# Start of the attention phase: clears of the padded query and gate rows moved to GpSimd, with gate split and weight split reordered around the first scores

A Trainium2 kernel in raw Bass, reviewed for correctness before it was run.

## The reference

~~~python
import math
import jax, jax.numpy as jnp
from jax import lax
import numpy as np
D_MODEL = 1024
BATCH = 1
SEQ = 1024
DEPTH = 2
PLE_DIM = 256
N_HEADS_DIFF = 4
DIFF_HEAD_DIM = 128
DIFF_HALF = DIFF_HEAD_DIM // 2
N_HEADS_FOX = 4
FOX_HEAD_DIM = 128
DIFF_W = N_HEADS_DIFF * DIFF_HEAD_DIM
FOX_W = N_HEADS_FOX * FOX_HEAD_DIM
MIX_W_EVEN = DIFF_W + FOX_W
EVEN_IN = 3 * DIFF_W + 3 * FOX_W + N_HEADS_FOX
Q_BLOCK = 128
GLA_HEADS = 4
GLA_DK = (D_MODEL // 2) // GLA_HEADS
GLA_DV = D_MODEL // GLA_HEADS
GLA_LOWRANK = 16
GLA_GATE_NORM = 16.0
GLA_CHUNK = 64
MIX_W_ODD = GLA_HEADS * GLA_DV
ODD_IN = 2 * GLA_HEADS * GLA_DK + 2 * GLA_HEADS * GLA_DV + GLA_LOWRANK
D_FF = 4 * D_MODEL
EPS = 1e-6
N_EVEN = (DEPTH + 1) // 2
N_ODD = DEPTH // 2
kernel_name = "hybrid_diff_fox_gla_trunk"
def rmsnorm(x, g):
    xf = x.astype(jnp.float32)
    y = xf * lax.rsqrt(jnp.mean(xf * xf, axis=-1, keepdims=True) + EPS)
    return (y * g.astype(jnp.float32)).astype(x.dtype)
def split_heads(t, n_heads):
    b, s, _ = t.shape
    return t.reshape(b, s, n_heads, -1).transpose(0, 2, 1, 3)
def merge_heads(t):
    b, h, s, d = t.shape
    return t.transpose(0, 2, 1, 3).reshape(b, s, h * d)
def split_cols(t, sizes):
    idx = [int(v) for v in np.cumsum(sizes)[:-1]]
    return jnp.split(t, idx, axis=-1)
def diff_attention(q, k, v, lam):
    b, h, s, _ = q.shape
    scale = DIFF_HALF ** -0.5
    q1, q2 = q[..., :DIFF_HALF] * scale, q[..., DIFF_HALF:] * scale
    k1, k2 = k[..., :DIFF_HALF], k[..., DIFF_HALF:]
    kpos = jnp.arange(s)
    def block(start):
        qb1 = lax.dynamic_slice_in_dim(q1, start, Q_BLOCK, axis=2)
        qb2 = lax.dynamic_slice_in_dim(q2, start, Q_BLOCK, axis=2)
        qpos = start + jnp.arange(Q_BLOCK)
        mask = kpos[None, :] <= qpos[:, None]
        s1 = jnp.einsum('bhqd,bhkd->bhqk', qb1, k1).astype(jnp.float32)
        s2 = jnp.einsum('bhqd,bhkd->bhqk', qb2, k2).astype(jnp.float32)
        a1 = jax.nn.softmax(jnp.where(mask, s1, -jnp.inf), axis=-1)
        a2 = jax.nn.softmax(jnp.where(mask, s2, -jnp.inf), axis=-1)
        w = (a1 - lam * a2).astype(v.dtype)
        return jnp.einsum('bhqk,bhkd->bhqd', w, v)
    out = lax.map(block, jnp.arange(s // Q_BLOCK) * Q_BLOCK)
    return out.transpose(1, 2, 0, 3, 4).reshape(b, h, s, -1)
def forgetting_attention(q, k, v, log_f):
    b, h, s, d = q.shape
    scale = d ** -0.5
    c = jnp.cumsum(log_f, axis=-1)
    kpos = jnp.arange(s)
    def block(start):
        qb = lax.dynamic_slice_in_dim(q, start, Q_BLOCK, axis=2)
        cb = lax.dynamic_slice_in_dim(c, start, Q_BLOCK, axis=2)
        qpos = start + jnp.arange(Q_BLOCK)
        mask = kpos[None, :] <= qpos[:, None]
        sc = jnp.einsum('bhqd,bhkd->bhqk', qb, k).astype(jnp.float32) * scale
        sc = sc + cb[..., :, None] - c[..., None, :]
        a = jax.nn.softmax(jnp.where(mask, sc, -jnp.inf), axis=-1)
        return jnp.einsum('bhqk,bhkd->bhqd', a.astype(v.dtype), v)
    out = lax.map(block, jnp.arange(s // Q_BLOCK) * Q_BLOCK)
    return out.transpose(1, 2, 0, 3, 4).reshape(b, h, s, d)
def gla_chunked(q, k, v, gk):
    b, h, s, dk = q.shape
    dv = v.shape[-1]
    L = GLA_CHUNK
    n = s // L
    def chunks(t):
        return t.reshape(b, h, n, L, t.shape[-1]).transpose(2, 0, 1, 3, 4)
    causal = jnp.arange(L)[:, None] >= jnp.arange(L)[None, :]
    def step(state, inp):
        qc, kc, vc, gc = inp
        bcum = jnp.cumsum(gc, axis=-2)
        o_inter = jnp.einsum('bhld,bhde->bhle', qc * jnp.exp(bcum), state)
        rel = bcum[:, :, :, None, :] - bcum[:, :, None, :, :]
        decay = jnp.exp(jnp.where(causal[:, :, None], rel, -jnp.inf))
        scores = jnp.einsum('bhid,bhjd,bhijd->bhij', qc, kc, decay)
        o_intra = jnp.einsum('bhij,bhjd->bhid', scores, vc)
        b_last = bcum[:, :, -1:, :]
        state = (jnp.exp(b_last[:, :, 0, :])[..., None] * state
                 + jnp.einsum('bhld,bhle->bhde', kc * jnp.exp(b_last - bcum), vc))
        return state, o_inter + o_intra
    s0 = jnp.zeros((b, h, dk, dv), jnp.float32)
    _, o = lax.scan(step, s0, (chunks(q), chunks(k), chunks(v), chunks(gk)))
    return o.transpose(1, 2, 0, 3, 4).reshape(b, h, s, dv)
def even_mixer(hn, w_in, b_f, lam_q1, lam_k1, lam_q2, lam_k2, g_sub, w_o, layer_idx):
    proj = hn @ w_in
    qa, ka, va, qb, kb, vb, fl = split_cols(
        proj, [DIFF_W, DIFF_W, DIFF_W, FOX_W, FOX_W, FOX_W, N_HEADS_FOX])
    lam_init = 0.8 - 0.6 * math.exp(-0.3 * layer_idx)
    f32 = jnp.float32
    lam = (jnp.exp(jnp.sum(lam_q1.astype(f32) * lam_k1.astype(f32)))
           - jnp.exp(jnp.sum(lam_q2.astype(f32) * lam_k2.astype(f32))) + lam_init)
    oa = diff_attention(split_heads(qa, N_HEADS_DIFF), split_heads(ka, N_HEADS_DIFF),
                        split_heads(va, N_HEADS_DIFF), lam)
    oa = rmsnorm(oa, g_sub) * (1.0 - lam_init)
    log_f = jax.nn.log_sigmoid((fl + b_f).astype(f32)).transpose(0, 2, 1)
    ob = forgetting_attention(split_heads(qb, N_HEADS_FOX), split_heads(kb, N_HEADS_FOX),
                              split_heads(vb, N_HEADS_FOX), log_f)
    o = jnp.concatenate([merge_heads(oa), merge_heads(ob).astype(oa.dtype)], axis=-1)
    return o @ w_o
def odd_mixer(hn, w_in, w_gk, b_gk, g_onorm, w_o):
    proj = hn @ w_in
    q, k, v, g, gl = split_cols(
        proj, [GLA_HEADS * GLA_DK, GLA_HEADS * GLA_DK, GLA_HEADS * GLA_DV,
               GLA_HEADS * GLA_DV, GLA_LOWRANK])
    f32 = jnp.float32
    gk = jax.nn.log_sigmoid((gl @ w_gk + b_gk).astype(f32)) / GLA_GATE_NORM
    o = gla_chunked(split_heads(q.astype(f32), GLA_HEADS) * (GLA_DK ** -0.5),
                    split_heads(k.astype(f32), GLA_HEADS),
                    split_heads(v.astype(f32), GLA_HEADS),
                    split_heads(gk, GLA_HEADS))
    o = rmsnorm(o, g_onorm).astype(hn.dtype)
    o = merge_heads(o) * jax.nn.silu(g)
    return o @ w_o
def mlp_sq_relu(hn, w_up, w_down):
    return jnp.square(jax.nn.relu(hn @ w_up)) @ w_down
def setup_inputs(seed: int = 0) -> dict:
    key = jax.random.key(seed)
    ks = jax.random.split(key, 32)
    def nrm(k, shape, scale):
        return jax.random.normal(k, shape, jnp.float32) * scale
    def gain(k, shape):
        return 1.0 + 0.02 * jax.random.normal(k, shape, jnp.float32)
    return {
        "x": nrm(ks[0], (BATCH, SEQ, D_MODEL), 1.0),
        "p": nrm(ks[1], (DEPTH, BATCH, SEQ, PLE_DIM), 1.0),
        "norm_mix": gain(ks[2], (DEPTH, D_MODEL)),
        "norm_mlp": gain(ks[3], (DEPTH, D_MODEL)),
        "norm_ple": gain(ks[4], (DEPTH, D_MODEL)),
        "norm_final": gain(ks[5], (D_MODEL,)),
        "even_w_in": nrm(ks[6], (N_EVEN, D_MODEL, EVEN_IN), D_MODEL ** -0.5),
        "even_b_f": jax.random.uniform(ks[7], (N_EVEN, N_HEADS_FOX), jnp.float32, 1.0, 4.0),
        "lam_q1": nrm(ks[8], (N_EVEN, DIFF_HALF), 0.1),
        "lam_k1": nrm(ks[9], (N_EVEN, DIFF_HALF), 0.1),
        "lam_q2": nrm(ks[10], (N_EVEN, DIFF_HALF), 0.1),
        "lam_k2": nrm(ks[11], (N_EVEN, DIFF_HALF), 0.1),
        "diff_subln": gain(ks[12], (N_EVEN, DIFF_HEAD_DIM)),
        "even_w_o": nrm(ks[13], (N_EVEN, MIX_W_EVEN, D_MODEL), MIX_W_EVEN ** -0.5),
        "odd_w_in": nrm(ks[14], (N_ODD, D_MODEL, ODD_IN), D_MODEL ** -0.5),
        "odd_w_gk": nrm(ks[15], (N_ODD, GLA_LOWRANK, GLA_HEADS * GLA_DK), GLA_LOWRANK ** -0.5),
        "odd_b_gk": nrm(ks[16], (N_ODD, GLA_HEADS * GLA_DK), 0.1),
        "gla_onorm": gain(ks[17], (N_ODD, GLA_DV)),
        "odd_w_o": nrm(ks[18], (N_ODD, MIX_W_ODD, D_MODEL), MIX_W_ODD ** -0.5),
        "w_up": nrm(ks[19], (DEPTH, D_MODEL, D_FF), D_MODEL ** -0.5),
        "w_down": nrm(ks[20], (DEPTH, D_FF, D_MODEL), D_FF ** -0.5),
        "w_ple_gate": nrm(ks[21], (DEPTH, D_MODEL, D_MODEL), D_MODEL ** -0.5),
        "w_ple_proj": nrm(ks[22], (DEPTH, PLE_DIM, D_MODEL), PLE_DIM ** -0.5),
    }
def reference(x, p, norm_mix, norm_mlp, norm_ple, norm_final,
              even_w_in, even_b_f, lam_q1, lam_k1, lam_q2, lam_k2, diff_subln, even_w_o,
              odd_w_in, odd_w_gk, odd_b_gk, gla_onorm, odd_w_o,
              w_up, w_down, w_ple_gate, w_ple_proj):
    h = x
    for i in range(DEPTH):
        j = i // 2
        hn = rmsnorm(h, norm_mix[i])
        if i % 2 == 0:
            h = h + even_mixer(hn, even_w_in[j], even_b_f[j], lam_q1[j], lam_k1[j],
                               lam_q2[j], lam_k2[j], diff_subln[j], even_w_o[j], i)
        else:
            h = h + odd_mixer(hn, odd_w_in[j], odd_w_gk[j], odd_b_gk[j],
                              gla_onorm[j], odd_w_o[j])
        h = h + mlp_sq_relu(rmsnorm(h, norm_mlp[i]), w_up[i], w_down[i])
        gate = jax.nn.sigmoid(rmsnorm(h, norm_ple[i]) @ w_ple_gate[i])
        h = h + gate * (p[i] @ w_ple_proj[i])
    return rmsnorm(h, norm_final)
_drawn_inputs = setup_inputs
def setup_inputs(seed=0):
    import zlib
    import numpy as np
    out = dict(_drawn_inputs(seed))
    spreads = {}
    factors = {'norm_ple': 49.634,
     'norm_final': 7.282,
     'lam_k1': 8.0,
     'lam_q2': 8.0,
     'diff_subln': 5.114,
     'odd_b_gk': 3.101,
     'gla_onorm': 30.901,
     'norm_mlp': 2.786}
    for name, (base, spread) in spreads.items():
        noise = np.random.default_rng([zlib.crc32(name.encode()), seed]).standard_normal(out[name].shape)
        drawn = base * np.exp(spread * noise) if base else spread * noise
        out[name] = __import__('jax').numpy.asarray(drawn.astype(out[name].dtype))
    for name, factor in factors.items():
        out[name] = (out[name] * factor).astype(out[name].dtype)
    return out
~~~

## The kernel before

This version passed the check below.

Parts that the change does not touch are left out, as marked.

~~~python
from contextlib import ExitStack
import concourse.bass as bass
from concourse import mybir
from concourse.alu_op_type import AluOpType as ALU
F32 = mybir.dt.float32
F32R = mybir.dt.float32r
I32 = mybir.dt.int32
ACT = mybir.ActivationFunctionType
AX = mybir.AxisListType.X
ds = bass.ds
P = 128
D = 1024
SEQ = 1024
KT = D // P
HALF = SEQ // 2
NQT = SEQ // P
FF = 4 * D
PAIRS = KT // 2
BLOCKS = 7
SUBS = FF // (2 * P)
UPS = SUBS
DOWN = ([(2, 0, 2), (3, 0, 2)] +
        [(q + 2 * h, 4 * c + 2 * h, 4) for c in range(4) for h in range(2) for q in range(2) if 4 * c + 2 * h < 14] +
        [(2, 14, 2), (3, 14, 2)])
TURNS = UPS + len(DOWN)
LAST = TURNS - 1
HEADS = 8
DIFF_HEADS = 4
FIRST_PRODUCTS = 16
GLA_HEADS = 4
DK = 128
DV = 256
LOWRANK = 16
LEVELS = 7
EPS = 1e-6
SIG_MIX1 = 2 * KT
SIG_GATE1 = SIG_MIX1 + 4 * GLA_HEADS
LAM_INIT = 0.8 - 0.6 * 1.0
MASKED = -1.0e30
LOW_ROW = 32
GATE_ROWS = LOW_ROW + DIFF_HEADS
SUB_LAG = DIFF_HEADS
O_ORDER = [0, 1, 2, 4, 5, 6, 3, 7]
PANELS_MIX = 1 + 3 * HEADS
PANELS_LAYER = PANELS_MIX + KT + 4 + KT
PANELS = 2 * PANELS_LAYER
LATE = 4
GROUPS_LATE = [(0, HALF), (HALF, HALF // 2), (HALF + HALF // 2, HALF // 2)]
LATE_UNITS = LATE * len(GROUPS_LATE)
FIRST_LATE = PANELS - LATE
LATE_SQUARES = 16 * 6 + 2 * (KT - LATE)
SCALED = {6: (0,), 7: (1, 2), 8: (3,), 9: (4,), 10: (5, 6), 11: (7,)}
ROOTED = {5: 0, 9: 1, 11: 2}
def late_tile(k):
    return (KT - LATE + k % LATE,) + GROUPS_LATE[k // LATE]
GROUPS = [1 if i < 4 else 2 for i in range(NQT)]
GROUPS_HEAD = sum(GROUPS)
# ... lines 58 to 65 left out
DIFF_SHARE = Share([4, 3] + [1, 2, 0, 1] + [1, 1, 0, 0] + [1, 0, 0, 1] * 2 + [1, 2, 3, 1] + [1, 1, 3, 1] +
                   [1, 1, 2, 1] + [8, 1, 3, 1], 6)
FOX_SHARE = Share([2, 1] + [1, 1, 0, 1] + [1, 1, 0, 2] * 2 + [1, 1, 0, 2] + [2, 1, 3, 1] * 3 + [2, 0, 3, 4], 6)
NO_SHARE = Share([0] * 34, 0)
WO_PLACES = {4 * i + 3: [i - 2] for i in range(2, NQT)}
WO_PLACES[4 * (NQT - 1) + 4] = [KT - 2]
GLA_SHARE = {n: Share(c, n) for n, c in {
# ... lines 73 to 75 left out
GATES = {8: 0, 12: 4, 6: 6}
# ... lines 77 to 126 left out
PLAN = [plan_layer(0), plan_layer(1)]
FOLD = [("A11", "B11", "A", True), ("S1", "T1", "D", True), ("A12", "B21", "A", False), ("S2", "T2", "B", True),
        ("S3", "T3", "E", True), ("S4", "B22", "D", False), ("A22", "T4", "E", True)]
W_BLOCK = [f[0] for f in FOLD]
X_BLOCK = [f[1] for f in FOLD]
A_RAW = {"A11": 0, "A12": 1, "A21": 2, "A22": 3}
S_PLACE = {"S2": "A11", "S3": "A21", "S4": "A12"}
S_COUNT = {"S1": 1, "S3": 2, "S2": 3, "S4": 4}
B_RAW = {"B11": 0, "B12": 1, "B21": 2, "B22": 3}
T_PLACE = {"T1": "B11", "T2": "B11", "T3": "B12", "T4": "B21"}
T_COUNT = {"T1": 1, "T3": 2, "T2": 3, "T4": 4}
FIRST_PAIRS = 3
UP_READS, DOWN_READS = 5, 7
RING = 4
AHEAD = 3
RAMP = {(15, 2): [(0, 0)], (15, 3): [(0, 1), (0, 2)], (15, 4): [(0, 3), (1, 0)], (15, 5): [(0, 4), (0, 5), (1, 1)],
# ... lines 143 to 145 left out
DEFERRED = [(0, 4)] + [(n, 0) for n in range(UPS + 4, TURNS, 2)]
# ... lines 147 to 158 left out
EARLY_TILES = {(LAST - 2, 4): 0, (LAST - 2, 6): 1}
WEIGHTS_FIRST = [(UPS - 1, 3)] + [(UPS, j) for j in range(3, BLOCKS)] + [(UPS + 1, j) for j in range(BLOCKS)]
FIRST_WEIGHTS = [(0, j) for j in range(4)]
TAKEN = [x for n in range(TURNS) for j in range(BLOCKS) for x in taken_in(n, j)]
assert sorted(TAKEN) == [(s, j) for s in range(SUBS) for j in range(BLOCKS)]
UP_EARLY = [(j, kk) for kk in range(4) for j in ((0, 1, 2, 3) if kk < 2 else (0, 1, 2))]
UP_LATE = [(3, 2), (3, 3)] + [(j, kk) for j in (4, 5, 6) for kk in range(4)]
UP_ORDER = UP_EARLY + UP_LATE
UP_LO = UP_ORDER
UP_T = ([(name, kk) for kk in range(2) for name in ("T1", "T2", "T3", "T4")] +
        [("T1", 2), ("T2", 2), ("T3", 2), ("T1", 3), ("T2", 3), ("T3", 3), ("T4", 2), ("T4", 3)])
TURN_READS = [UP_READS if n < UPS + PAIRS else DOWN_READS for n in range(TURNS)]
LAYER_READS = sum(TURN_READS)
COPIES = 2 * (UPS + PAIRS)
# ... lines 173 to 186 left out
def build_trunk(nc, x_t, p_t, panels, w_fl, folds, gains, b_f, lam_vec, g_sub, w_gk, b_gk, g_on, out_t):
    m_dram = nc.dram_tensor("level_masks", [P, 8 * P], F32, kind="Internal").ap()
    h_dram = nc.dram_tensor("h_spill", [KT, P, SEQ], F32, kind="Internal").ap()
    hid_dram = nc.dram_tensor("hidden", [SUBS, 4, P, HALF], F32, kind="Internal").ap()
    t_dram = nc.dram_tensor("hidden_sums", [FIRST_PAIRS, 4, P, HALF], F32, kind="Internal").ap()
    ctx = ExitStack()
    with ctx:
        def overlay(*groups):
            made = {}
            for group in groups[1:]:
                with ExitStack() as inner:
                    for name, shape, dt in group:
                        made[name] = inner.enter_context(nc.sbuf_tensor(name, shape, dt))
            for name, shape, dt in groups[0]:
                made[name] = ctx.enter_context(nc.sbuf_tensor(name, shape, dt))
            return made
        def sb(name, shape, dt=F32):
            return ctx.enter_context(nc.sbuf_tensor(name, shape, dt))
        def sem(name):
            return ctx.enter_context(nc.semaphore(name))
# ... lines 207 to 261 left out
        def fl_part(t, col):
            return t[:, 0, :, col:col + DIFF_HEADS]
        q_twice, q_rest, k_pair = (q_hi, q_lo), (q1_rest, q2_rest), (k_hi, k_lo)
        mask_r = sb("mask_r", [P, P], F32R)
        negones_r = sb("negones_r", [P, P], F32R)
# ... lines 267 to 274 left out
        QS = 0
        ONE, NEGLAM = 8, 9
        GSUB, BF, BGK, GON = 10, 11, 12, 16
        LAM1, LAM2 = 18, 19
        NEG, L, RL = 20, 24, 28
        C2 = 32
        SEL = 36
        EB = 40
        EPSC = 60
        MARK = 50
        gemm_ps = ctx.enter_context(nc.psum_tensor("gemm_ps", [P, 2, HALF], F32))
        s_ps = ctx.enter_context(nc.psum_tensor("s_ps", [P, 2, SEQ], F32))
        to_ps = ctx.enter_context(nc.psum_tensor("to_ps", [P, SEQ], F32))
        BANKS = [{"A": s_ps[:, 0, 0:HALF], "B": s_ps[:, 0, HALF:SEQ], "D": s_ps[:, 1, 0:HALF], "E": s_ps[:, 1, HALF:SEQ]},
                 {"A": gemm_ps[:, 0], "B": gemm_ps[:, 1], "D": to_ps[:, 0:HALF], "E": to_ps[:, HALF:SEQ]}]
        C12 = [zs[:, 0], zs[:, 1]]
        C22, C21, C11 = sumsq[:, 0], zt[:, 0], sumsq[:, 1]
        SUM_U2 = [zs[:, 0], sumsq[:, 0], zt[:, 1], rstd[:, 0:HALF]]
        SUM_P7 = [zs[:, 1], sumsq[:, 1], zt[:, 0], rstd[:, HALF:SEQ]]
        G_PART, T_PART = rstd[:, 0:HALF], rstd[:, HALF:SEQ]
        S1_PART = state[:].rearrange("p a n -> p (a n)")
        w_loaded = [sem("w_loaded0"), sem("w_loaded1")]
        w_hi_ready, w_lo_ready = sem("w_hi_ready"), sem("w_lo_ready")
        unit_ready, unit_free = sem("unit_ready"), sem("unit_free")
        x_hi_ready, x_lo_ready = sem("x_hi_ready"), sem("x_lo_ready")
        sq_ready, sq_added = sem("sq_ready"), sem("sq_added")
        norm_sum, norm_ms, norm_root = sem("norm_sum"), sem("norm_ms"), sem("norm_root")
        x_first = sem("x_first")
        x_loaded = [sem(f"x_loaded{o}") for o in range(KT)]
        gains_loaded, const_loaded, const_ready = sem("gains_loaded"), sem("const_loaded"), sem("const_ready")
        fl_cleared = sem("fl_cleared")
        gp_const, lam_exp, ph_ready = sem("gp_const"), sem("lam_exp"), sem("ph_ready")
        v_step, a_step, g_step = sem("v_step"), sem("a_step"), sem("g_step")
        qk_hi_ready, qk_lo_ready = sem("qk_hi_ready"), sem("qk_lo_ready")
        q_second_ready = sem("q_second_ready")
        vt_ready, v_hi_ready, v_lo_ready = sem("vt_ready"), sem("v_hi_ready"), sem("v_lo_ready")
        scores_ready, negmax_ready, exp_ready, w_ready = (sem("scores_ready"), sem("negmax_ready"),
                                                          sem("exp_ready"), sem("weights_ready"))
        coef_ready, scaled_ready = sem("coef_ready"), sem("scaled_ready")
        masks_stored, masks_loaded = sem("masks_stored"), sem("masks_loaded")
        tr_ready, tr_hi, tr_lo = sem("tr_ready"), sem("tr_hi"), sem("tr_lo")
        pv_ready, o_evacuated = sem("pv_ready"), sem("o_evacuated")
        sub_sq, sub_sum, sub_ms, sub_root, sub_done = (sem("sub_sq"), sem("sub_sum"), sem("sub_ms"),
# ... lines 318 to 607 left out
        def _(pe):
# ... lines 609 to 615 left out
            def norm_sums(n, out=s_ps[:, 0]):
                for half in range(2):
                    pe.wait_ge(sq_added, 16 * n + 15 + half)
                    nc.tensor.matmul(out[:, half_cols(half)], ones[:], sumsq[:, half], start=True,
                                     stop=True).then_inc(norm_sum, 1)
            def unit(p, half, hi, lo, x_base=None, k_order=range(KT), places=range(KT), half_major=False):
                s, u = p.parity, p.times(2) + half
# ... lines 623 to 658 left out
            def attention(hd, diff, share):
# ... lines 660 to 753 left out
                values(3)
            def gk_sums(hd, out=to_ps):
                pe.wait_ge(gk_w, hd.at(1))
                for half in range(2):
# ... lines 758 to 822 left out
            def rest_of_layer(layer):
# ... lines 824 to 869 left out
                for j, p in enumerate(st["ple"]):
                    if j == 3:
# ... lines 872 to 875 left out
                        panel(Idx(st["gate"] + 1), b_hi, b_lo)
                        norm_sums(st["norm"] + 2, to_ps)
                    s, half = p % 2, j // 2
                    pe.wait_ge(w_lo_ready, p + 1)
# ... lines 880 to 897 left out
            for k in range(KT):
                for p in range(2):
                    if k == 0:
                        pe.wait_ge(w_lo_ready, p + 1)
                    for half in range(2):
                        pe.wait_ge(x_lo_ready, 2 * k + half + 1)
                        out = gemm_ps[:, half] if p == 0 else to_ps[:, half_cols(half)]
                        if p == 0:
                            last = stacked(out, whi[:, p, k], a_hi[:, k, half_cols(half)],
# ... lines 907 to 912 left out
            norm_sums(st["norm"])
            pe.wait_ge(ph_ready, 1)
            for n, out in enumerate((s_ps[:, 1], gemm_ps[:].rearrange("p h n -> p (h n)"))):
                p = st["heads"] + 1 + n
                pe.wait_ge(w_lo_ready, p + 1)
                if n:
                    pe.wait_ge(unit_free, 2)
                for half in range(2):
                    for k in range(KT):
                        last = product(out[:, half_cols(half)], whi[:, p % 2, k], wlo[:, p % 2, k],
                                       a_hi[:, k, half_cols(half)], a_lo[:, k, half_cols(half)], k == 0, k == KT - 1)
                    last.then_inc(unit_ready, 1)
            for hd in range(DIFF_HEADS):
                attention(Idx(hd), True, DIFF_SHARE)
            for hd in range(DIFF_HEADS, HEADS):
                attention(Idx(hd), False, FOX_SHARE if hd < HEADS - 1 else NO_SHARE)
            rest_of_layer(0)
            st = PLAN[1]
            pe.wait_ge(w_lo_ready, st["mix"] + 1)
            pe.wait_ge(unit_free, 2 * st["mix"])
            for half in range(2):
                for n in range(KT):
                    pe.wait_ge(x_lo_ready, st["x_mix"] + 2 * n + half + 1)
                    last = stacked(gemm_ps[:, half], whi[:, st["mix"] % 2, n], a_hi[:, n, half_cols(half)],
                                   a_lo[:, n, half_cols(half)], n == 0, n == KT - 1)
                last.then_inc(unit_ready, 1)
            norm_sums(st["norm"])
            p = Idx(st["heads"])
            for j, out in enumerate((to_ps[:].rearrange("p (h n) -> p h n", n=HALF), gemm_ps)):
                pe.wait_ge(w_lo_ready, st["heads"] + j + 1)
                for half in range(2):
# ... lines 944 to 960 left out
            def late_sums(n):
# ... lines 962 to 966 left out
                if last:
                    pe.wait_ge(sq_ready, LATE_SQUARES + LATE_UNITS)
                    ins = nc.tensor.matmul(out, ones[:], zs[:, (LATE_UNITS - 1) % 2, 0:size], start=False, stop=True,
                                           skip_group_check=True)
                ins.then_inc(norm_sum, 1)
            for k in range(LATE_UNITS):
                _, c, size = late_tile(k)
# ... lines 974 to 984 left out
        def _(gp):
# ... lines 986 to 993 left out
            steps.link(nc.gpsimd.memset(ident[:], 0.0))
            steps.link(nc.gpsimd.affine_select(out=ident[:], in_=ident[:], compare_op=ALU.not_equal, fill=1.0,
                                               base=0, pattern=[[-1, P]], channel_multiplier=1))
            steps.link(nc.gpsimd.memset(colc[:, SEL:SEL + DIFF_HEADS], 0.0))
            for row in (0, LOW_ROW):
                sel = colc[:, SEL:SEL + DIFF_HEADS]
                steps.link(nc.gpsimd.affine_select(out=sel, in_=sel, compare_op=ALU.not_equal, fill=1.0, base=-row,
                                                   pattern=[[-1, DIFF_HEADS]], channel_multiplier=1))
            steps.link(nc.gpsimd.memset(mask_f, 0.0))
            nc.gpsimd.affine_select(out=mask_f, in_=mask_f, compare_op=ALU.is_ge, fill=MASKED,
                                    base=0, pattern=[[-1, P]], channel_multiplier=1).then_inc(gp_const, 1)
            def add_squares(n, o, half):
# ... lines 1006 to 1008 left out
            def tile_squares(n, o, first):
                for half in range(2):
                    a = add_squares(n, o, half)
                    if first:
                        if n >= 1:
                            gp.wait_ge(norm_sum, 2 * n)
                        nc.gpsimd.tensor_copy(sumsq[:, half], zs[:, half]).then_inc(sq_added, 1)
                    else:
                        gp.wait_ge(sq_added, a.at(-1))
                        nc.gpsimd.tensor_tensor(sumsq[:, half], sumsq[:, half], zs[:, half],
                                                ALU.add).then_inc(sq_added, 1)
            def all_squares(n, after=None):
# ... lines 1021 to 1027 left out
            for lv in range(LEVELS):
                half_block = 64 >> lv
                v = lmask_built[:, lv].rearrange("p (b n) -> p b n", n=2 * half_block)
                nb = P // (2 * half_block)
                steps.link(nc.gpsimd.memset(v, 1.0))
                steps.link(nc.gpsimd.memset(v[:, :, 0:half_block], 0.0))
                steps.link(nc.gpsimd.affine_select(out=v, in_=v, compare_op=ALU.is_ge, fill=0.0, base=0,
                                                   pattern=[[-2 * half_block, nb], [0, 2 * half_block]],
                                                   channel_multiplier=1))
                steps.link(nc.gpsimd.affine_select(out=v, in_=v, compare_op=ALU.is_ge, fill=0.0,
                                                   base=half_block - 1,
                                                   pattern=[[2 * half_block, nb], [0, 2 * half_block]],
                                                   channel_multiplier=-1))
            steps.link(nc.gpsimd.tensor_copy(lmask_built[:, LEVELS], ident[:]))
            gp.dma_start(m_dram, lmask_built[:].rearrange("p a n -> p (a n)")).then_inc(masks_stored, 16)
            for layer, st in enumerate(PLAN):
                if layer == 1:
                    gp.wait_ge(h_spilled, 16 * KT)
                    gp.wait_ge(x_lo_ready, st["x_mix"] + 16)
                    gp.wait_ge(masks_stored, 16)
                    gp.dma_start(lmask[:].rearrange("p a n -> p (a n)"), m_dram).then_inc(masks_loaded, 16)
                    for n in range(2 * GLA_HEADS):
                        d, e = (t[:, half_cols(n % 2)] for t in (dec, lev))
                        gp.wait_ge(on_sq, n + 1)
                        nc.gpsimd.tensor_tensor(d, d, e, ALU.add).then_inc(on_added, 1)
                def w_sum(n, name):
                    t = turn_of(layer, n)
# ... lines 1055 to 1067 left out
                    out, in0, in1, op = {"S1": (s1, a21, a22, ALU.add), "S3": (a21, a21, a11, ALU.subtract),
                                         "S2": (a11, s1, a11, ALU.subtract), "S4": (a12, a12, a11, ALU.subtract)}[name]
                    nc.gpsimd.tensor_tensor(out, in0, in1, op).then_inc(w_sums_ready, 1)
                def x_sum(s, name):
                    if name == "T1":
# ... lines 1073 to 1082 left out
                    out, in0, in1 = t_parts(s, name)
                    nc.gpsimd.tensor_tensor(out, in0, in1, ALU.subtract).then_inc(t_ready, 1)
                def x_sums(n, j):
                    for s, i in taken_in(n, j):
# ... lines 1087 to 1099 left out
                def tail_add(q, i):
# ... lines 1101 to 1103 left out
                    out, add = [(u3, u2), (piece(2 * q, 1), u2), (piece(2 * q + 1, 0), u3), (piece(2 * q + 1, 1), u3)][i]
                    nc.gpsimd.tensor_tensor(out, out, add, ALU.add).then_inc(tail_added, 1)
                def last_sums():
                    gp.wait_ge(fold_read, reads(layer, LAST - 1))
# ... lines 1108 to 1154 left out
            for k in range(LATE_UNITS - 1):
# ... lines 1156 to 1158 left out
                out = group_cols(sumsq[:], n)
                nc.gpsimd.tensor_tensor(out, out, zs[:, k % 2, 0:size], ALU.add).then_inc(sq_added, 1)
        @block.scalar
        def _(act):
            steps = Chain(act, a_step)
            A = nc.scalar.activation
            eps = colc[:, EPSC:EPSC + 1]
            def w_hi(p):
                if p.at() is not None and isinstance(p.at(), int) and p.at() >= PANELS:
                    return
# ... lines 1169 to 1183 left out
            def norm_root_of(n, src=s_ps[:, 0]):
                for half in range(2):
                    act.wait_ge(norm_sum, 2 * n + half + 1)
                    r = rstd[:, half_cols(half)]
                    A(r, src[:, half_cols(half)], ACT.Ln, scale=1.0 / D, bias=eps).then_inc(norm_ms, 1)
# ... lines 1189 to 1207 left out
            def split_qk(hd, diff):
# ... lines 1209 to 1213 left out
                for mp in range(2):
                    split_k(hd, mp)
                    split_q(mp)
                    second_q(mp)
            def split_gates(hd):
                A(cm[0:GATE_ROWS], c_row[0:GATE_ROWS], ACT.Copy,
                  scale=colc[0:GATE_ROWS, hd.cols(1, add=SEL - DIFF_HEADS)]).then_inc(cm_hi_ready, 1)
            def split_o(src, o, halves=(0, 1)):
# ... lines 1222 to 1225 left out
            def attention(hd, diff, share, following, next_diff):
                maps = 2 if diff else 1
                last_head = share is NO_SHARE
                def next_weights(p, u):
                    if u % 2:
                        w_hi(p + 2)
                take = taker(share, hd.times(3) + (PLAN[0]["heads"] + 3), next_weights)
                def exps(i, mp):
                    n = (i + 1) * P
                    act.wait_ge(negmax_ready, task(hd, i, mp, diff).at(1))
                    pair = mp if diff else i % 2
                    c = 2 * (i % 2) + mp
                    A(prob[:, pair, row_place(i, n) if diff else slice(0, n)], s_ps[:, pair, 0:n], ACT.Exp, bias=colc[:, NEG + c:NEG + c + 1],
                      accum_out=colc[:, L + c:L + c + 1]).then_inc(exp_ready, 1)
                for mp in range(maps):
                    exps(0, mp)
                act.wait_ge(vt_ready, hd.at(1))
                A(v_hi[:].rearrange("p a n -> p (a n)"), to_ps[:], ACT.Copy).then_inc(v_hi_ready, 1)
                if not diff:
                    A(v_t[:], o_raw[:, hd.cols(1, scale=1, add=-SUB_LAG)].rearrange("p a n -> p (a n)"),
                      ACT.Square).then_inc(sub_sq, 1)
                if last_head:
                    act.wait_ge(unit_ready, 2 * PLAN[0]["wo"])
                done = 0
                for i in range(NQT):
                    ahead = i + 1 == NQT and following and next_diff
                    if ahead:
                        split_k(hd + 1, 0)
                    if diff:
# ... lines 1255 to 1319 left out
            def gla_head(hd, share, first, following):
# ... lines 1321 to 1341 left out
                act.wait_ge(ktok_sum, hd.at(1))
                A(k_tok[:], to_ps[:], ACT.Copy).then_inc(ktok_ready, 1)
                for c in range(NQT):
                    take(11 + c)
# ... lines 1346 to 1365 left out
            def rest_of_layer(layer):
# ... lines 1367 to 1406 left out
                def copy_p(n, j):
# ... lines 1408 to 1413 left out
                    else:
# ... lines 1415 to 1417 left out
                        if n == 0:
                            act.wait_ge(norm_sum, 2 * (st["norm"] + 1) + 2)
                    name, out = ("A", C12[n % 2]) if j == 1 else ("D", C22)
                    A(out, BANKS[n % 2][name], ACT.Copy).then_inc(p_copied, 1)
# ... lines 1422 to 1565 left out
                def finish_gated(o, half):
                    act.wait_ge(h_ready, o.times(2).at(16 * layer + half + 1))
                    finish(st["norm"] + 3, o, half, a_hi if layer == 0 else None)
                def gate(o, weights=True, raw=False):
                    p = o + (st["tail"] + 4)
                    for half in range(2):
# ... lines 1572 to 1604 left out
            def late_gates():
# ... lines 1606 to 1614 left out
                def root(n):
                    c, size = GROUPS_LATE[n]
                    r = rstd[:, c:c + size]
                    ln_exp_tables()
                    act.wait_ge(norm_sum, 2 * 6 + n + 1)
                    A(r, late_bank(n), ACT.Ln, scale=1.0 / D, bias=eps).then_inc(norm_ms, 1)
                    act.wait_ge(norm_ms, 2 * 6 + n + 1)
# ... lines 1622 to 1638 left out
            ln_exp_tables()
            act.wait_ge(fl_cleared, 1)
            act.wait_ge(w_loaded[0], 16)
            A(fl_part(whi, LOW_ROW), fl_raw.rearrange("p (k c) -> p k c", k=KT), ACT.Copy)
# ... lines 1643 to 1650 left out
            for half in range(2):
                first_hi(0, half)
            w_hi(Idx(1))
            for o in range(1, KT):
                for half in range(2):
# ... lines 1656 to 1661 left out
            A(mask_r[:], mask_f, ACT.Copy)
            act.wait_ge(const_ready, 1)
            A(negones_r[:], ones[:], ACT.Copy, scale=-1.0).then_inc(ph_ready, 1)
            w_hi(Idx(2))
            norm_root_of(0)
            act.wait_ge(const_ready, 2)
            A(colc[:, LAM1:LAM1 + 2], colc[:, LAM1:LAM1 + 2], ACT.Exp).then_inc(lam_exp, 1)
            w_hi(Idx(3))
            act.wait_ge(fl_ready, 1)
            log_sigmoid_part(prob[0:GATE_ROWS, 0], prob[0:GATE_ROWS, 1]).then_inc(fl_log, 1)
            w_hi(Idx(4))
            split_qk(Idx(0), True)
            w_hi(Idx(5))
            act.wait_ge(fl_done, 1)
            split_gates(Idx(DIFF_HEADS))
            for hd in range(DIFF_HEADS):
                attention(Idx(hd), True, DIFF_SHARE, True, hd < DIFF_HEADS - 1)
            for hd in range(DIFF_HEADS, HEADS):
                attention(Idx(hd), False, FOX_SHARE if hd < HEADS - 1 else NO_SHARE, hd < HEADS - 1, False)
            rest_of_layer(0)
            st = PLAN[1]
            w_hi(Idx(st["mix"] + 2))
            w_hi(Idx(st["heads"] + 2))
            gk_logs(Idx(0))
            for j in range(1, 4):
                w_hi(Idx(st["heads"] + 2 + j))
            gla_head(Idx(0), GLA_SHARE[8], Idx(st["heads"] + 4), True)
            with act.Fori(1, GLA_HEADS - 1) as i:
# ... lines 1690 to 1695 left out
            for half in range(2):
# ... lines 1697 to 1701 left out
                if half == 0:
                    output_gate(Idx(st["heads"] + 23), (1,), False)
                    w_hi(Idx(st["heads"] + 25))
            ln_exp_tables()
            rest_of_layer(1)
            late_gates()
        @block.vector
        def _(dve):
            steps = Chain(dve, v_step)
            V = nc.vector
            def w_lo(p):
                if isinstance(p.at(), int) and p.at() >= PANELS:
                    return
# ... lines 1715 to 1730 left out
            def bank(half, rows=P):
                return gemm_ps[0:rows, half]
            def evacuate_raw(hd, u, src=None, weights=True):
                p = hd.times(3) + (PLAN[0]["heads"] + u // 2)
                half = u % 2
# ... lines 1736 to 1753 left out
            def split_qk(hd, diff):
# ... lines 1755 to 1759 left out
                for n, (raw, hi, lo) in enumerate(((q_raw, q_hi, q_lo), (k_raw, k_hi, k_lo))):
                    dve.wait_ge(qk_hi_ready, hd.times(2).at(n + 1))
                    V.tensor_tensor(lo[:], raw[:], hi[:], ALU.subtract).then_inc(qk_lo_ready, 1)
            def split_gates(hd):
                dve.wait_ge(cm_hi_ready, hd.at(1 - DIFF_HEADS))
                low = slice(LOW_ROW, GATE_ROWS)
                V.scalar_tensor_tensor(cm[low], c_row[low], colc[low, hd.cols(1, add=SEL - DIFF_HEADS)],
                                       cm[low], ALU.mult, ALU.subtract).then_inc(cm_lo_ready, 1)
            def split_o(src, x, o, halves=(0, 1)):
                for n, half in enumerate(halves):
# ... lines 1770 to 1779 left out
            def attention(hd, diff, share, following, next_diff):
                maps = 2 if diff else 1
                last_head = share is NO_SHARE
                take = taker(share, lambda u: evacuate_raw(hd + 1, u))
                x_o = PLAN[0]["x_o"]
                ahead = following and next_diff
                def negmax(i, mp):
                    n = (i + 1) * P
                    dve.wait_ge(scores_ready, task(hd, i, mp, diff).at(1))
                    c = NEG + 2 * (i % 2) + mp
                    V.tensor_reduce(colc[:, c:c + 1], s_ps[:, mp if diff else i % 2, 0:n], AX, ALU.max,
                                    negate=True).then_inc(negmax_ready, 1)
                def evacuate(c):
                    dve.wait_ge(pv_ready, hd.times(4).at(c + 1))
                    V.tensor_copy(o_raw[:, hd.cols(1), c * 256:(c + 1) * 256].rearrange("p a n -> p (a n)"),
                                  to_ps[:, HALF:HALF + 256]).then_inc(o_evacuated, 1)
                for mp in range(maps):
                    negmax(0, mp)
                dve.wait_ge(v_hi_ready, hd.at(1))
                V.tensor_tensor(v_lo[:].rearrange("p a n -> p (a n)"), to_ps[:], v_hi[:].rearrange("p a n -> p (a n)"),
                                ALU.subtract).then_inc(v_lo_ready, 1)
                def reciprocals(i):
                    c = 2 * (i % 2)
                    dve.wait_ge(exp_ready, task(hd, i, maps - 1, diff).at(1))
                    steps.link(V.reciprocal(colc[:, RL + c:RL + c + maps], colc[:, L + c:L + c + maps]))
                def weights(i):
                    n, c = (i + 1) * P, 2 * (i % 2)
                    reciprocals(i)
                    V.tensor_scalar(prob[:, i % 2, 0:n], prob[:, i % 2, 0:n], colc[:, RL + c:RL + c + 1], None,
                                    ALU.mult).then_inc(w_ready, 1)
                def coefficients(i):
# ... lines 1811 to 1819 left out
                else:
                    weights(0)
                for i in range(NQT):
                    n, c = (i + 1) * P, 2 * (i % 2)
# ... lines 1824 to 1842 left out
                    if i + 1 < NQT and not diff:
                        weights(i + 1)
                    for g in range(GROUPS[i]):
                        n = min(4, i + 1 - 4 * g)
# ... lines 1847 to 1884 left out
            def gk_cumulate(hd):
                dve.wait_ge(gk_log, hd.at(1))
                log_sigmoid(b_cum[:], q_dec[:], 1.0 / 16.0)
                steps.link(V.tensor_tensor_scan(b_cum[:], resets[:], q_dec[:], 0.0, ALU.mult, ALU.add))
            def gk_start(hd, src=to_ps[:]):
                dve.wait_ge(gk_sum, hd.at(1))
                V.tensor_scalar(b_cum[:], src, colc[:, hd.cols(1, add=BGK)], None, ALU.add).then_inc(gk_in, 1)
# ... lines 1892 to 1952 left out
            def gla_head(hd, share, first, following):
# ... lines 1954 to 2014 left out
                for c in range(NQT):
                    take(11 + c)
                    if c < NQT - 1:
                        dve.wait_ge(st_sum, hd.times(NQT - 1).at(c + 1))
                        if c == 0:
                            V.tensor_copy(state_c(0), to_ps[:, 0:DV]).then_inc(st_ready, 1)
                        else:
                            V.scalar_tensor_tensor(state_c(c), state_c(c - 1), colc[:, EB + c:EB + c + 1],
                                                   to_ps[:, 0:DV], ALU.mult, ALU.add).then_inc(st_ready, 1)
                        dve.wait_ge(st_ready, hd.times(NQT - 1).at(c + 1))
                    dve.wait_ge(gla_o, hd.times(NQT).at(c + 1))
# ... lines 2026 to 2050 left out
            def rest_of_layer(layer):
# ... lines 2052 to 2263 left out
                def next_lo(o, half):
                    if layer == 0:
                        split_lo(n, o, half, o.times(2) + (PLAN[1]["x_mix"] + half), a_hi, a_lo)
                def gate(o, weights=True):
                    p = o + (st["tail"] + 4)
                    for half in range(2):
# ... lines 2270 to 2330 left out
                if layer == 1:
# ... lines 2332 to 2335 left out
                    return
                w_lo(Idx(st["tail"] + 8))
                for o in range(3, KT):
                    gate(Idx(o))
            V.memset(ones[:], 1.0).then_inc(const_ready, 1)
            V.memset(whi[:, 0].bitcast(F32), 0.0).then_inc(fl_cleared, 1)
            V.memset(colc[:, QS:QS + DIFF_HEADS], 64 ** -0.5).then_inc(o_evacuated, 1)
            V.memset(colc[:, QS + DIFF_HEADS:QS + HEADS], 128 ** -0.5)
# ... lines 2344 to 2358 left out
            for o in range(KT):
                for half in range(2):
                    split_lo(0, Idx(o), half, Idx(2 * o + half), a_hi, a_lo)
                if o == 0:
                    w_lo(Idx(1))
                if o >= 2:
                    first_add(o - 1)
            first_add(KT - 1)
            dve.wait_ge(const_loaded, 16 * 6)
            for t in range(2):
                steps.link(V.tensor_tensor(k_raw[:, 256 + t * 64:256 + (t + 1) * 64], lam_in[:, 2 * t * 64:(2 * t + 1) * 64],
                                           lam_in[:, (2 * t + 1) * 64:(2 * t + 2) * 64], ALU.mult))
            V.tensor_reduce(colc[:, LAM1:LAM1 + 2], k_raw[:, 256:384].rearrange("p (t n) -> p t n", t=2), AX,
                            ALU.add).then_inc(const_ready, 1)
            w_lo(Idx(2))
            dve.wait_ge(ph_ready, 1)
            V.memset(q1_rest[64:128].bitcast(F32), 0.0)
            V.memset(cm[:].bitcast(F32), 0.0)
            norm_scale(0)
            V.memset(q2_rest[0:64].bitcast(F32), 0.0)
            F = GATE_ROWS
            for half in range(2):
                dve.wait_ge(unit_ready, half + 1)
                rest = slice(P // 2, P // 2 + F)
                V.tensor_tensor(prob[0:F, 1, half_cols(half)], gemm_ps[rest, half], rstd[rest, half_cols(half)], ALU.mult)
                V.tensor_tensor(prob[0:F, 0, half_cols(half)], bank(half, F), rstd[0:F, half_cols(half)],
                                ALU.mult).then_inc(unit_free, 1)
            for u in range(2):
                evacuate_raw(Idx(0), u, to_ps[:, half_cols(u)])
            dve.wait_ge(unit_free, 2)
            V.scalar_tensor_tensor(prob[0:F, 0], prob[0:F, 0], colc[0:F, BF:BF + 1], prob[0:F, 1], ALU.add,
                                   ALU.add).then_inc(fl_ready, 1)
            dve.wait_ge(lam_exp, 1)
            steps.link(V.tensor_tensor(colc[:, NEGLAM:NEGLAM + 1], colc[:, LAM2:LAM2 + 1], colc[:, LAM1:LAM1 + 1],
                                       ALU.subtract))
            steps.link(V.tensor_scalar(colc[:, NEGLAM:NEGLAM + 1], colc[:, NEGLAM:NEGLAM + 1], LAM_INIT, None,
                                       ALU.subtract))
            steps.link(V.tensor_scalar(colc[:, GSUB:GSUB + 1], colc[:, GSUB:GSUB + 1], 1.0 - LAM_INIT, None, ALU.mult))
            for u in range(2, 4):
                evacuate_raw(Idx(0), u, s_ps[:, 1, half_cols(u % 2)])
            dve.wait_ge(fl_log, 1)
            log_sigmoid(prob[0:F, 0], prob[0:F, 1], 1.0)
            steps.link(V.memset(prob[0:F, 0], 1.0))
            V.tensor_tensor_scan(c_row[0:F], prob[0:F, 0], prob[0:F, 1], 0.0, ALU.mult,
                                 ALU.add).then_inc(fl_done, 1)
            for mp in range(2):
                k_rest_of(Idx(0), mp)
                q_rest_of(mp)
                evacuate_raw(Idx(0), 4 + mp)
            split_gates(Idx(DIFF_HEADS))
            for hd in range(DIFF_HEADS):
                attention(Idx(hd), True, DIFF_SHARE, True, hd < DIFF_HEADS - 1)
            dve.wait_ge(masks_stored, 16)
            for hd in range(DIFF_HEADS, HEADS):
                attention(Idx(hd), False, FOX_SHARE if hd < HEADS - 1 else NO_SHARE, hd < HEADS - 1, False)
            rest_of_layer(0)
            st = PLAN[1]
            steps.link(V.tensor_copy(wgk_r[:], wgk_all[:]))
            for rows in (slice(P // 4, P // 2), slice(3 * P // 4, P)):
                V.tensor_tensor(wgk_r[rows], wgk_all[rows], wgk_r[rows], ALU.subtract)
            norm_scale(st["norm"])
            for half in range(2):
# ... lines 2421 to 2426 left out
            V.tensor_copy(wgk_h[:], wgk_r[:, 0:DK]).then_inc(gk_w, 1)
            w_lo(Idx(st["mix"] + 2))
            V.memset(att[:], 0.0)
            steps.link(V.memset(resets[:], 1.0))
# ... lines 2431 to 2433 left out
            for u in range(2):
                evacuate_vqk(p, u, to_ps[:, half_cols(u)])
            gk_start(Idx(0), s_ps[:, 1])
            gk_cumulate(Idx(0))
# ... lines 2438 to 2482 left out
def kernel(**inputs):
# ... lines 2484 to 2505 left out
    W = DIFF_HEADS * P
# ... lines 2507 to 2539 left out
    args = [nc.dram_tensor(k, v.shape, mybir.dt.from_np(v.dtype), kind="ExternalInput").ap()
            for k, v in arrays.items()]
    args.append(nc.dram_tensor("out_t", [KT, P, SEQ], F32, kind="ExternalOutput").ap())
# ... lines 2543 to 2547 left out
~~~

## The change

The change shortens the path from the first projections to the first attention scores. Three zero fills (`cm`, the unused half of `q1_rest`, the unused half of `q2_rest`) move from the Vector engine to GpSimd, which is idle after building the level masks. A new semaphore, `rows_cleared`, tells ScalarE and TensorE when they are done. The forget-gate sum is issued before the first query evacuation. The split of panel 5 and of the first gate row waits until after the first score maximum, where both engines would otherwise sit idle.

~~~diff
--- before.py
+++ after.py
@@ -301,9 +301,9 @@
         norm_sum, norm_ms, norm_root = sem("norm_sum"), sem("norm_ms"), sem("norm_root")
         x_first = sem("x_first")
         x_loaded = [sem(f"x_loaded{o}") for o in range(KT)]
         gains_loaded, const_loaded, const_ready = sem("gains_loaded"), sem("const_loaded"), sem("const_ready")
-        fl_cleared = sem("fl_cleared")
+        fl_cleared, rows_cleared = sem("fl_cleared"), sem("rows_cleared")
         gp_const, lam_exp, ph_ready = sem("gp_const"), sem("lam_exp"), sem("ph_ready")
         v_step, a_step, g_step = sem("v_step"), sem("a_step"), sem("g_step")
         qk_hi_ready, qk_lo_ready = sem("qk_hi_ready"), sem("qk_lo_ready")
         q_second_ready = sem("q_second_ready")
@@ -921,8 +921,9 @@
                     for k in range(KT):
                         last = product(out[:, half_cols(half)], whi[:, p % 2, k], wlo[:, p % 2, k],
                                        a_hi[:, k, half_cols(half)], a_lo[:, k, half_cols(half)], k == 0, k == KT - 1)
                     last.then_inc(unit_ready, 1)
+            pe.wait_ge(rows_cleared, 3)
             for hd in range(DIFF_HEADS):
                 attention(Idx(hd), True, DIFF_SHARE)
             for hd in range(DIFF_HEADS, HEADS):
                 attention(Idx(hd), False, FOX_SHARE if hd < HEADS - 1 else NO_SHARE)
@@ -1038,8 +1039,15 @@
                                                    base=half_block - 1,
                                                    pattern=[[2 * half_block, nb], [0, 2 * half_block]],
                                                    channel_multiplier=-1))
             steps.link(nc.gpsimd.tensor_copy(lmask_built[:, LEVELS], ident[:]))
+            gp.wait_ge(ph_ready, 1)
+            nc.gpsimd.memset(cm[:].bitcast(F32), 0.0).then_inc(rows_cleared, 1)
+            gp.wait_ge(rows_cleared, 1)
+            nc.gpsimd.memset(q1_rest[64:128].bitcast(F32), 0.0).then_inc(rows_cleared, 1)
+            gp.wait_ge(norm_sum, 2)
+            gp.wait_ge(rows_cleared, 2)
+            nc.gpsimd.memset(q2_rest[0:64].bitcast(F32), 0.0).then_inc(rows_cleared, 1)
             gp.dma_start(m_dram, lmask_built[:].rearrange("p a n -> p (a n)")).then_inc(masks_stored, 16)
             for layer, st in enumerate(PLAN):
                 if layer == 1:
                     gp.wait_ge(h_spilled, 16 * KT)
@@ -1238,8 +1246,12 @@
                     A(prob[:, pair, row_place(i, n) if diff else slice(0, n)], s_ps[:, pair, 0:n], ACT.Exp, bias=colc[:, NEG + c:NEG + c + 1],
                       accum_out=colc[:, L + c:L + c + 1]).then_inc(exp_ready, 1)
                 for mp in range(maps):
                     exps(0, mp)
+                    if mp == 0 and hd.at() == 0:
+                        w_hi(Idx(5))
+                        act.wait_ge(rows_cleared, 1)
+                        split_gates(Idx(DIFF_HEADS))
                 act.wait_ge(vt_ready, hd.at(1))
                 A(v_hi[:].rearrange("p a n -> p (a n)"), to_ps[:], ACT.Copy).then_inc(v_hi_ready, 1)
                 if not diff:
                     A(v_t[:], o_raw[:, hd.cols(1, scale=1, add=-SUB_LAG)].rearrange("p a n -> p (a n)"),
@@ -1670,11 +1682,9 @@
             act.wait_ge(fl_ready, 1)
             log_sigmoid_part(prob[0:GATE_ROWS, 0], prob[0:GATE_ROWS, 1]).then_inc(fl_log, 1)
             w_hi(Idx(4))
             split_qk(Idx(0), True)
-            w_hi(Idx(5))
             act.wait_ge(fl_done, 1)
-            split_gates(Idx(DIFF_HEADS))
             for hd in range(DIFF_HEADS):
                 attention(Idx(hd), True, DIFF_SHARE, True, hd < DIFF_HEADS - 1)
             for hd in range(DIFF_HEADS, HEADS):
                 attention(Idx(hd), False, FOX_SHARE if hd < HEADS - 1 else NO_SHARE, hd < HEADS - 1, False)
@@ -1794,8 +1804,11 @@
                     V.tensor_copy(o_raw[:, hd.cols(1), c * 256:(c + 1) * 256].rearrange("p a n -> p (a n)"),
                                   to_ps[:, HALF:HALF + 256]).then_inc(o_evacuated, 1)
                 for mp in range(maps):
                     negmax(0, mp)
+                    if mp == 0 and hd.at() == 0:
+                        w_lo(Idx(5))
+                        split_gates(Idx(DIFF_HEADS))
                 dve.wait_ge(v_hi_ready, hd.at(1))
                 V.tensor_tensor(v_lo[:].rearrange("p a n -> p (a n)"), to_ps[:], v_hi[:].rearrange("p a n -> p (a n)"),
                                 ALU.subtract).then_inc(v_lo_ready, 1)
                 def reciprocals(i):
@@ -2370,25 +2383,21 @@
                                            lam_in[:, (2 * t + 1) * 64:(2 * t + 2) * 64], ALU.mult))
             V.tensor_reduce(colc[:, LAM1:LAM1 + 2], k_raw[:, 256:384].rearrange("p (t n) -> p t n", t=2), AX,
                             ALU.add).then_inc(const_ready, 1)
             w_lo(Idx(2))
-            dve.wait_ge(ph_ready, 1)
-            V.memset(q1_rest[64:128].bitcast(F32), 0.0)
-            V.memset(cm[:].bitcast(F32), 0.0)
             norm_scale(0)
-            V.memset(q2_rest[0:64].bitcast(F32), 0.0)
             F = GATE_ROWS
             for half in range(2):
                 dve.wait_ge(unit_ready, half + 1)
                 rest = slice(P // 2, P // 2 + F)
                 V.tensor_tensor(prob[0:F, 1, half_cols(half)], gemm_ps[rest, half], rstd[rest, half_cols(half)], ALU.mult)
                 V.tensor_tensor(prob[0:F, 0, half_cols(half)], bank(half, F), rstd[0:F, half_cols(half)],
                                 ALU.mult).then_inc(unit_free, 1)
-            for u in range(2):
-                evacuate_raw(Idx(0), u, to_ps[:, half_cols(u)])
             dve.wait_ge(unit_free, 2)
             V.scalar_tensor_tensor(prob[0:F, 0], prob[0:F, 0], colc[0:F, BF:BF + 1], prob[0:F, 1], ALU.add,
                                    ALU.add).then_inc(fl_ready, 1)
+            for u in range(2):
+                evacuate_raw(Idx(0), u, to_ps[:, half_cols(u)])
             dve.wait_ge(lam_exp, 1)
             steps.link(V.tensor_tensor(colc[:, NEGLAM:NEGLAM + 1], colc[:, LAM2:LAM2 + 1], colc[:, LAM1:LAM1 + 1],
                                        ALU.subtract))
             steps.link(V.tensor_scalar(colc[:, NEGLAM:NEGLAM + 1], colc[:, NEGLAM:NEGLAM + 1], LAM_INIT, None,
@@ -2403,10 +2412,10 @@
                                  ALU.add).then_inc(fl_done, 1)
             for mp in range(2):
                 k_rest_of(Idx(0), mp)
                 q_rest_of(mp)
-                evacuate_raw(Idx(0), 4 + mp)
-            split_gates(Idx(DIFF_HEADS))
+            for u in range(4, 6):
+                evacuate_raw(Idx(0), u, weights=False)
             for hd in range(DIFF_HEADS):
                 attention(Idx(hd), True, DIFF_SHARE, True, hd < DIFF_HEADS - 1)
             dve.wait_ge(masks_stored, 16)
             for hd in range(DIFF_HEADS, HEADS):
~~~

## The check

The check is the build for the chip, then a run in the instruction-level simulator with its race detector on. The run must end, and the outputs must be finite and agree with the reference within bounds. The ways it can end:

A. it passes
B. a data race: two accesses to the same memory (SBUF, PSUM or DRAM) that nothing orders, a PSUM bank conflict among them
C. a semaphore race: a wait that different increments can meet, or an increment or clear that is not ordered with a wait and can change what the wait sees
D. deadlock or hang: instructions wait on each other for ever, whether the build finds the cycle, the simulator stops, or the run times out
E. NaN or inf turns up in an output or on the way
F. wrong values: finite, but they differ from the reference by more than the check allows
G. a read of memory that was never written or still holds another tile's data, or an access out of bounds
H. the build refuses the kernel: no space, an operand or instruction that the hardware rules do not allow, or a check of the builder such as low-precision accumulation
I. the chip stops the program with an error

## The review, before the run

**Clears against older tenants of the same bytes (greatest risk).** The old code ran these clears on VectorE, after `first_add(KT - 1)`, the lambda products and `w_lo(Idx(2))`. GpSimd now has only `gp.wait_ge(ph_ready, 1)` for `cm` and `q1_rest[64:128]`.

`ph_ready` follows ScalarE's read of `mask_f` and its earlier prologue work. It does not follow VectorE's last `first_add` or the lambda reads. If `q1_rest` or `cm` shared bytes with the squares buffer, this would be a race. The overlay table is not shown. The old `ph_ready` wait points to `mask_f` as the tenant. The lambda scratch is visibly in `k_raw`.

For `q2_rest` the new wait is `gp.wait_ge(norm_sum, 2)`. The old clear sat behind `norm_scale(0)`, which fits sharing with `sumsq`. PE's two matmuls are the last readers of `sumsq`, and they wait on `sq_added` 15 and 16. So `norm_sum` at 2 also covers every VectorE add into it. The separate wait suggests that the layout was consulted.

**Clears against new users.**
- PE waits `rows_cleared` for 3 before `attention(Idx(0))`, so it reads no uncleared row.
- `q_rest_of` should write the opposite 64 partitions to those GpSimd clears, since each clear covers only the padding half.
- `cm`: ScalarE waits `rows_cleared` for 1 before its Copy. VectorE follows through `cm_hi_ready`, and PE also has its wait for 3.
- Later reuse of these bytes follows PE's reads, which follow the clears.

**`rows_cleared` counts.** There are three increments, all from GpSimd, and the second and third are each preceded by a wait on the previous one. Waits for 1, 2 and 3 each have one meaning.

**VectorE loses its `ph_ready` wait.** `norm_scale(0)` depends on ScalarE's `norm_root_of(0)`, which is issued after the `ph_ready` instruction. That ordering is kept.

**`unit_free`.** The two gate evacuations still give counts 1 and 2. VectorE's wait for 2 now directly follows them. PE's `if n: pe.wait_ge(unit_free, 2)` is met by the same two increments.

**Gate path.** `fl_ready` now comes before evacuations 0 and 1. The `w_lo(Idx(3))` inside evacuation 1 needs `w_hi(Idx(3))`, which ScalarE issues before it waits on `fl_ready`, so there is no cycle. ScalarE still waits `fl_done` before `exps(0, 0)` overwrites `prob[:, 0]`, so the scan has finished with `prob`.

**Deadlock around the first scores.**
- VectorE runs `negmax(0,0)`, `w_lo(5)`, gate split, `negmax(0,1)`.
- ScalarE runs `exps(0,0)`, `w_hi(5)`, gate split, `exps(0,1)`.
- `w_lo(5)` needs `w_hi(5)`, which needs only `negmax(0,0)`, the load and panel 3's units (`unit_ready` 8). PE issues those units before attention.
- `DIFF_SHARE` sums to 48, six units of eight products. Panel 5 begins at product 17, while the first two slots take only 4+3. PE reaches both first scores without panel 5.
- GpSimd's waits depend only on prologue work.

**Panel order.** `weights=False` on evacuations 4 and 5 removes the implicit `w_lo(5)`, and the call in attention restores it once, guarded by `hd.at() == 0`. `w_hi(6)` and `w_lo(6)` come at unit 1 of the next head, so ready counts stay in order.

**Mask store.** It now follows the new waits. Its chained writes are complete by then, and VectorE still waits `masks_stored` before the forgetting heads.

**Operands and numerics.** The memsets use the same fp32 bitcast views and legal partition starts. GpSimd touches only SBUF, as the Trainium skill's "GPSIMD Engine Reference" requires. Values do not change.

**Least trusted place:** `nc.gpsimd.memset(q1_rest[64:128].bitcast(F32), 0.0)`, protected only by `ph_ready`.

Chances: A 0.71, B 0.16, C 0.02, D 0.05, E 0.01, F 0.02, G 0.01, H 0.015, I 0.005.

Forecast: A.

## The result

The version passed the check. It also gave the right result on a Trainium2 chip.

## An earlier try

An earlier version of this change failed with a data race:

~~~text
RaceCondition: Serialization hazard (Pool instruction with Q7 core 0 writing SBUF partitions 64-79 then Pool instruction with Q7 core 4 writing SBUF partitions 64-79): the earlier instruction is Pool instruction #49 and engine Pool is only synchronized with Pool instructions through #48 when the current instruction issues; two Q7 cores both reading, or both writing, the same 16 SBUF partitions at the same time can corrupt data and hang the Pool engine (seen on trn2 hardware). Make the Pool engine wait for the earlier instruction's completion before it issues the current one.
Earlier instruction:
I-13813 :  PL Memset wait:S[ph_ready]>=1 out=[dt.float32@q1_rest_set+65536:[[1024, 64], [1, 1024]]] mode=Const constant=0  update:S[rows_cleared]++1
Current instruction:
I-13814 :  PL Memset out=[dt.float32@cm_set:[[1024, 128], [1, 1024]]] mode=Const constant=0  update:S[rows_cleared]++1
~~~

From that version to this one:

~~~diff
--- before.py
+++ after.py
@@ -1035,21 +1035,23 @@
                 steps.link(nc.gpsimd.affine_select(out=v, in_=v, compare_op=ALU.is_ge, fill=0.0, base=0,
                                                    pattern=[[-2 * half_block, nb], [0, 2 * half_block]],
                                                    channel_multiplier=1))
                 steps.link(nc.gpsimd.affine_select(out=v, in_=v, compare_op=ALU.is_ge, fill=0.0,
                                                    base=half_block - 1,
                                                    pattern=[[2 * half_block, nb], [0, 2 * half_block]],
                                                    channel_multiplier=-1))
             steps.link(nc.gpsimd.tensor_copy(lmask_built[:, LEVELS], ident[:]))
             gp.wait_ge(ph_ready, 1)
+            nc.gpsimd.memset(cm[:].bitcast(F32), 0.0).then_inc(rows_cleared, 1)
+            gp.wait_ge(rows_cleared, 1)
             nc.gpsimd.memset(q1_rest[64:128].bitcast(F32), 0.0).then_inc(rows_cleared, 1)
-            nc.gpsimd.memset(cm[:].bitcast(F32), 0.0).then_inc(rows_cleared, 1)
             gp.wait_ge(norm_sum, 2)
+            gp.wait_ge(rows_cleared, 2)
             nc.gpsimd.memset(q2_rest[0:64].bitcast(F32), 0.0).then_inc(rows_cleared, 1)
             gp.dma_start(m_dram, lmask_built[:].rearrange("p a n -> p (a n)")).then_inc(masks_stored, 16)
             for layer, st in enumerate(PLAN):
                 if layer == 1:
                     gp.wait_ge(h_spilled, 16 * KT)
                     gp.wait_ge(x_lo_ready, st["x_mix"] + 16)
                     gp.wait_ge(masks_stored, 16)
                     gp.dma_start(lmask[:].rearrange("p a n -> p (a n)"), m_dram).then_inc(masks_loaded, 16)
                     for n in range(2 * GLA_HEADS):
@@ -1241,19 +1243,19 @@
                     act.wait_ge(negmax_ready, task(hd, i, mp, diff).at(1))
                     pair = mp if diff else i % 2
                     c = 2 * (i % 2) + mp
                     A(prob[:, pair, row_place(i, n) if diff else slice(0, n)], s_ps[:, pair, 0:n], ACT.Exp, bias=colc[:, NEG + c:NEG + c + 1],
                       accum_out=colc[:, L + c:L + c + 1]).then_inc(exp_ready, 1)
                 for mp in range(maps):
                     exps(0, mp)
                     if mp == 0 and hd.at() == 0:
                         w_hi(Idx(5))
-                        act.wait_ge(rows_cleared, 2)
+                        act.wait_ge(rows_cleared, 1)
                         split_gates(Idx(DIFF_HEADS))
                 act.wait_ge(vt_ready, hd.at(1))
                 A(v_hi[:].rearrange("p a n -> p (a n)"), to_ps[:], ACT.Copy).then_inc(v_hi_ready, 1)
                 if not diff:
                     A(v_t[:], o_raw[:, hd.cols(1, scale=1, add=-SUB_LAG)].rearrange("p a n -> p (a n)"),
                       ACT.Square).then_inc(sub_sq, 1)
                 if last_head:
                     act.wait_ge(unit_ready, 2 * PLAN[0]["wo"])
                 done = 0
~~~

## Which parts matter

Each of these was run through the same check:

- the change without its part at lines 925 to 1042 (from `for hd in range(DIFF_HEADS):`) of the kernel before: read memory that it had not written, or went out of bounds ("RuntimeError: Attempt to read data for sbuf tensor q1_rest (id: 58) accessed memory that's partially uninitialized")
- the change without its part at lines 2374 to 2387 (from `dve.wait_ge(ph_ready, 1)`) of the kernel before: failed with a data race ("RaceCondition: Single-core race (core 0) / WRITE(q1_rest) without proper synchronization with prior op WRITE(q1_rest) which is Pool instruction #50, but this WRITE is only synchronized with Pool instructions through #19. / Prior Instruction I-13815 :  PL Memset wait:S[rows_cleared]>=1 out=[dt.float32@q1_rest_set+65536:[[1024, 64], [1, 1024]]] mode=Const constant=0  update:S[rows_cleared]++1")

## Why

**Two Pool clears on the same partitions.** The earlier try decides this place. It issued the clear of `q1_rest[64:128]` and then the clear of `cm[:]` with no wait between them. The tool stopped it: Q7 core 0 was writing partitions 64-79 for the first, and Q7 core 4 could be writing partitions 64-79 for the second.

The message names two different tensors, `q1_rest_set` and `cm_set`; the clash it reports is over partitions, not over shared bytes. The message also shows that a 64-row memset starting at row 64 gives rows 64-79 to core 0. The full `cm` memset gives them to core 4.

The Trainium skill's "GPSIMD Engine Reference" says that consecutive Pool instructions are no barrier between the cores. It asks for a wait on completion where one core reads what another core wrote, and the tool message asks for the same between two writes. This version has that wait: `gp.wait_ge(rows_cleared, 1)` stands between the `cm` clear and the `q1_rest` clear. `gp.wait_ge(rows_cleared, 2)` stands before the `q2_rest` clear. That last clear covers rows 0-63, disjoint from the `q1_rest` rows, so whether its wait is needed was not run.

**Who may use the cleared rows.** All three clears raise `rows_cleared`, one after another, so 1 means `cm` and 3 means all.
- ScalarE waits for 1 before its Copy into `cm[0:GATE_ROWS]`. In the earlier try `cm` came second and the wait was for 2, so the number moved with the order. A wait for 1 under the old order would have been met by `q1_rest` (not run).
- VectorE writes `cm[low]` after `cm_hi_ready`, which that Copy raises.
- TensorE waits for 3 before `attention(Idx(0), ...)`.

Leaving out the part at lines 925 to 1042, which holds the TensorE wait and the Pool clears, gave a read of "partially uninitialized" `q1_rest`. So the padding half is really read and these clears are what fills it. Dropping the TensorE wait alone was not run.

**The old clears had to go.** With the part at lines 2374 to 2387 left out, VectorE kept its own memsets (and its first two evacuations in their old place), and the detector found WRITE(q1_rest) against Pool instruction #50. VectorE was synchronized with Pool only through #19. The waits on `ph_ready` order each engine after ScalarE, and neither after the other.

**No cycle around the third clear.** Pool waits `norm_sum` for 2 before clearing `q2_rest`. In TensorE's code `norm_sums(st["norm"])` comes first and `pe.wait_ge(rows_cleared, 3)` later, so the sums are out before TensorE waits. With the wait above the sums, TensorE would wait for Pool and Pool for TensorE (not run).

**No cycle around the gate split.** In VectorE's code `negmax(0, 0)` comes first and `split_gates`, which waits `cm_hi_ready`, after it. In ScalarE's code `exps(0, 0)`, which waits `negmax_ready`, comes first and the Copy that raises `cm_hi_ready` after it. Had only ScalarE's `split_gates` moved, VectorE would wait for a Copy that stands behind a maximum VectorE had not yet issued (not run). That the `weights=False` on the evacuations keeps `w_lo(Idx(5))` from running twice is inferred from the names; that body is left out.

**Gate sum moved up.** `fl_ready` follows `dve.wait_ge(unit_free, 2)`, and the two multiplications that raise it stand directly before. ScalarE waits `fl_done` before the first `exps` overwrites `prob`.

**Not settled.** The overlay groups are left out, so which older tensors share bytes with `cm`, `q1_rest` and `q2_rest` is not shown. That `ph_ready` and `norm_sum` cover them rests on the passing race check and the right result on a chip, not on the printed code. No run tested the `norm_sum` wait or the moved gate sum by itself.

## On a chip

This version was also run on a Trainium2 chip and gave the right result, so the simulator's pass is not alone. One right run does not show how often an unordered pair of Pool clears would do harm; that such a pair can corrupt data and hang the Pool engine on trn2 rests on the tool message from the earlier try.

## The review in hindsight

The forecast of A was right. What decided it was the engine-by-engine trace: TensorE waits `rows_cleared` for 3, ScalarE for 1, and VectorE follows through `cm_hi_ready`. The review also placed `negmax(0,0)` and `exps(0,0)` ahead of the gate split in both queues.

One real gap remains. Of the waits between the clears it said "Waits for 1, 2 and 3 each have one meaning", and so treated them as counting only. It never asked whether two Pool memsets of different tensors may overlap on the same partitions, which is where the earlier try failed. The code held the hint: `gp.wait_ge(rows_cleared, 1)` separates writes to two tensors with no data passing between them.

It named the clear of `q1_rest[64:128]` as least trusted, which is one half of the failing pair. Its reason was different: older users of the same bytes under `ph_ready`. No run bore that worry out, and the left-out overlay list kept it from being closed by reading.

## What to carry to other kernels

When work moves to GpSimd, compare the partition ranges of Pool instructions that no completion wait separates, even where the tensors differ. Two that start at different partitions can put different Q7 cores on the same rows, and program order does not separate them; check that Pool waits for the earlier one's completion. When the order of increments on a shared semaphore changes, restate every wait number against the new order. When a clear moves to another engine, delete the old one, since a wait that both engines share on a third does not order the two writes.
